# A change to a kernel

A Trainium2 kernel in raw Bass. Each change is traced through the code before it is run; then its result is given, and at the end why.

## The inputs

From the reference program:

~~~python
D_MODEL = 2048
BATCH = 1
SEQ = 256
DEPTH = 2
CHUNK = 64
N_MIXERS = 2
N_FOX = (DEPTH + 1) // 2
N_RWKV = DEPTH // 2
FOX_HEADS = 16
FOX_HEAD_DIM = D_MODEL // FOX_HEADS
Q_BLOCK = 128
RWKV_HEAD_DIM = 64
RWKV_HEADS = D_MODEL // RWKV_HEAD_DIM
DECAY_LORA = 96
AAA_LORA = 96
GATE_LORA = 256
D_FF = 5632
CONV_WIDTH = 3
NORM_EPS = 1e-6
GN_EPS = 64e-5
kernel_name = "hybrid_fox_rwkv7_convffn_adaln"
_drawn_inputs = setup_inputs
def setup_inputs(seed: int = 0) -> dict:
    key = jax.random.key(seed)
    ks = jax.random.split(key, 32)
    D, F, H, N = D_MODEL, D_FF, FOX_HEADS, RWKV_HEAD_DIM
    nrm = lambda k, shape, s: jax.random.normal(k, shape, jnp.float32) * s
    return {
        "x": nrm(ks[0], (BATCH, SEQ, D), 1.0),
        "c": nrm(ks[1], (BATCH, D), 1.0),
        "mod_w": nrm(ks[2], (DEPTH, D, 6 * D), 0.5 * D ** -0.5),
        "mod_b": nrm(ks[3], (DEPTH, 6 * D), 0.01),
        "norm_g": 1.0 + nrm(ks[4], (DEPTH, 4, D), 0.05),
        "fox_w_in": nrm(ks[5], (N_FOX, D, 3 * D + H), D ** -0.5),
        "fox_b_f": jax.random.uniform(ks[6], (N_FOX, H), jnp.float32, 1.0, 5.0),
        "fox_w_out": nrm(ks[7], (N_FOX, D, D), D ** -0.5),
        "rwkv_mu": jax.random.uniform(ks[8], (N_RWKV, 6, D), jnp.float32),
        "rwkv_w0": jax.random.uniform(ks[9], (N_RWKV, D), jnp.float32, -6.0, -1.0),
        "rwkv_w1": nrm(ks[10], (N_RWKV, D, DECAY_LORA), D ** -0.5),
        "rwkv_w2": nrm(ks[11], (N_RWKV, DECAY_LORA, D), 0.1 * DECAY_LORA ** -0.5),
        "rwkv_a0": nrm(ks[12], (N_RWKV, D), 0.1),
        "rwkv_a1": nrm(ks[13], (N_RWKV, D, AAA_LORA), D ** -0.5),
        "rwkv_a2": nrm(ks[14], (N_RWKV, AAA_LORA, D), 0.1 * AAA_LORA ** -0.5),
        "rwkv_g1": nrm(ks[15], (N_RWKV, D, GATE_LORA), D ** -0.5),
        "rwkv_g2": nrm(ks[16], (N_RWKV, GATE_LORA, D), GATE_LORA ** -0.5),
        "rwkv_k_k": 0.85 + nrm(ks[17], (N_RWKV, D), 0.05),
        "rwkv_k_a": 1.0 + nrm(ks[18], (N_RWKV, D), 0.05),
        "rwkv_r_k": nrm(ks[19], (N_RWKV, RWKV_HEADS, N), 0.1),
        "rwkv_w_r": nrm(ks[20], (N_RWKV, D, D), D ** -0.5),
        "rwkv_w_k": nrm(ks[21], (N_RWKV, D, D), D ** -0.5),
        "rwkv_w_v": nrm(ks[22], (N_RWKV, D, D), D ** -0.5),
        "rwkv_w_o": nrm(ks[23], (N_RWKV, D, D), D ** -0.5),
        "rwkv_gn_w": 1.0 + nrm(ks[24], (N_RWKV, D), 0.05),
        "rwkv_gn_b": nrm(ks[25], (N_RWKV, D), 0.01),
        "ffn_w_in": nrm(ks[26], (DEPTH, D, 2 * F), D ** -0.5),
        "ffn_conv_w": nrm(ks[27], (DEPTH, CONV_WIDTH, 2 * F), CONV_WIDTH ** -0.5),
        "ffn_conv_b": nrm(ks[28], (DEPTH, 2 * F), 0.01),
        "ffn_w_out": nrm(ks[29], (DEPTH, F, D), F ** -0.5),
    }
def setup_inputs(seed=0):
    import zlib
    import numpy as np
    out = dict(_drawn_inputs(seed))
    spreads = {}
    factors = {'rwkv_w1': 8.0,
     'rwkv_w2': 8.0,
     'rwkv_a0': 4.289,
     'rwkv_a1': 4.235,
     'rwkv_a2': 4.248,
     'rwkv_gn_w': 4.083,
     'rwkv_gn_b': 8.0,
     'ffn_conv_b': 8.0}
    for name, (base, spread) in spreads.items():
        noise = np.random.default_rng([zlib.crc32(name.encode()), seed]).standard_normal(out[name].shape)
        drawn = base * np.exp(spread * noise) if base else spread * noise
        out[name] = __import__('jax').numpy.asarray(drawn.astype(out[name].dtype))
    for name, factor in factors.items():
        out[name] = (out[name] * factor).astype(out[name].dtype)
    return out
~~~

## The kernel

This version passes the check below. Parts that the changes do not touch are left out, as marked.

~~~python
import math
from contextlib import ExitStack
import numpy as np
import concourse.bass as bass
from concourse import mybir
F32 = mybir.dt.float32
F32R = mybir.dt.float32r
I32 = mybir.dt.int32
ALU = mybir.AluOpType
ACT = mybir.ActivationFunctionType
AX_X = mybir.AxisListType.X
ds = bass.ds
P = 128
D = 2048
S = 256
FF = 5632
KT = D // P
FT = FF // P
TT = S // P
SLAB = 256
NSLAB = D // SLAB
HEADS = 16
LORA = 96
HD = 64
CH = S // HD
NR, NH = 4, 4
PIECE_KT = 4
NORM_EPS, GN_EPS = 1e-6, 64e-5
DECAY_RATE = -math.exp(-0.5)
# ... lines 30 to 35 stand in the diff
C_MU = 448
C_CONVW = 544
C_CONVB = C_CONVW + 6 * 2 * FT
C_ALL = C_CONVB + 2 * 2 * FT
MODT = 96
K_ID, K_ONE, K_BLK, K_I64, K_MBK, K_ML, K_EPS = 0, 128, 256, 384, 448, 576, 640
K_MAIN = 644
# ... lines 43 to 69 left out
class Phase:
    raw_count = weight_count = unit_count = 0
    ring_count = [0, 0]
    holder = {}
# ... lines 74 to 80 stand in the diff
        self.nw, self.units = pattern.count("W"), (len(pattern) - pattern.count("W")) // KT
        self.w_at = [k for k, c in enumerate(pattern) if c == "W"]
        self.m_at = [k for k, c in enumerate(pattern) if c != "W"]
# ... lines 84 to 113 left out
    def weight(self, i, w):
        return i * self.nw + (self.w0 + w + 1)
    def unit(self, i, u=0):
        return i * self.units + (self.unit0 + u + 1)
class Steps:
    def __init__(self, sem, names, first=""):
        self.sem, self.names, self.first, self.next = sem, names.split(), first.split(), 0
        assert len(set(self.names + self.first)) == len(self.names + self.first), names
    def inc(self, name):
        n = self.next - len(self.first)
        due = self.first[self.next] if n < 0 else self.names[n % len(self.names)]
        assert due == name, (due, name)
        self.next += 1
        return self.sem, 1
    def at(self, name, i=0):
        if name in self.first:
            return self.sem, self.first.index(name) + 1
        return self.sem, i * len(self.names) + (len(self.first) + self.names.index(name) + 1)
# ... lines 132 to 134 left out
def at_start(i, n):
    return isinstance(i, int) and i == 0 and n <= 0
def spread(w, m, kind="m"):
    out, given = "", 0
    for n in range(w):
        out += "W"
        while given < m * (n + 1) // w:
            out, given = out + kind, given + 1
    return out
# ... lines 144 to 151 stand in the diff
    ph_up[0] = Phase(UP_GROUPS, "WWWW" + spread(UP_GROUP * 8 - 6, KT, "M") + "WW", early=4)
    ph_up_rest = Phase(UP_ITERS - UP_GROUPS * UP_GROUP, "W" * 8)
    ph_down[0] = Phase(2, "WWWW" + spread(4 * DOWN_PIECES - 4, KT), early=4)
    ph_lora = Phase(1, "W" * 8, early=4)
    ph_rkv = [Phase(4, "W" * 8) for _ in range(3)]
    ph_chunk = Phase(8, "m" * (KT // 2), gemv=1)
# ... lines 158 to 165 stand in the diff
        def sem(name):
            return ctx.enter_context(nc.semaphore(name))
        top = nc.sbuf_usable_end
        base = (nc.sbuf_base + 31) // 32 * 32
        O_X = base
        O_XS = O_X + 4 * KT * S
        O_RAW = O_XS + 8 * KT * S
        O_HI = O_RAW + NR * 4096
        O_LO = O_HI + NH * 4096
        O_ACT = O_LO + NH * 4096
        O_SMALL = O_ACT + 8 * FT * S
        def at(name, offset, shape, dt=F32):
            n = 4
            for s in shape[1:]:
                n *= s
            return nc.alloc_sbuf_tensor_at(name, shape, dt, offset=offset), offset + n
        def take(region, name, shape, dt=F32):
            region[0] = (region[0] + 31) // 32 * 32
            t, region[0] = at(name, region[0], shape, dt)
            assert region[0] <= region[1], (name, region)
            return t
        x, _ = at("x", O_X, [P, KT, S])
        xs, _ = at("xs", O_XS, [P, KT, 2, S], F32R)
        y, _ = at("y", O_XS, [P, KT, S])
        sq, _ = at("sq", O_XS + 4 * KT * S, [P, KT, S])
        raw, _ = at("raw", O_RAW, [P, NR, 1024])
        whi, _ = at("whi", O_HI, [P, NH, 4, SLAB], F32R)
        wlo, _ = at("wlo", O_LO, [P, NH, 4, SLAB], F32R)
        act, _ = at("act", O_ACT, [P, FT, 2, S], F32R)
        small = [O_SMALL, top]
        col = take(small, "col", [P, C_ALL])
        con = take(small, "con", [P, K_MAIN])
        mod = take(small, "mod", [P, 2 * MODT])
# ... lines 199 to 216 stand in the diff
        fend = small[0]
        ub, e = at("ub", o_macc, [P, 4, S + 2])
        tb4, _ = at("tb4", o_macc, [P, 4, S])
        vb, e = at("vb", (e + 31) // 32 * 32, [P, 4, S])
        small[0] = max(small[0], e)
        r = [O_ACT, O_SMALL]
# ... lines 223 to 228 stand in the diff
        wfl = take(r, "wfl", [P, KT, HEADS], F32R)
        bf = take(r, "bf", [HEADS, 1])
        gz = take(r, "gz", [HEADS, S])
        ga = take(r, "ga", [HEADS, S])
        gb = take(r, "gb", [HEADS, S])
# ... lines 234 to 238 left out
        oner = take(r, "oner", [HEADS, P], F32R)
# ... lines 240 to 250 left out
        rk, _ = at("rk", O_ACT, [P, KT, 2, S])
        O_V = O_ACT + 8 * KT * S
        O_HB = O_V + 8 * KT * S
        vfm, _ = at("vfm", O_V, [P, KT, S])
# ... lines 255 to 263 left out
        xsb, _ = at("xsb", O_V, [P, KT, 2, S], F32R)
# ... lines 265 to 279 left out
        csum = take(r1, "csum", [P, 2 * CH * HD])
# ... lines 281 to 290 left out
        arb = [take(r3, f"arb{q}", [P, 2, CH, HD]) for q in range(2)]
        lw = take(r3, "lw", [P, 4, SLAB])
# ... lines 293 to 299 stand in the diff
        nr8 = take(r1, "nr8", [P, 8])
# ... lines 301 to 308 stand in the diff
        ps = [duo[b // 2][:, b % 2, :] for b in range(4)]
        ps += [ctx.enter_context(nc.psum_tensor(f"ps{b}", [P, 512], F32)) for b in range(4, 8)]
        pmod = ps[7]
        ident, ones, blk = (con[:, k:k + P] for k in (K_ID, K_ONE, K_BLK))
# ... lines 313 to 317 left out
        w_used = sem("w_used")
        mod_summed = sem("mod_summed")
        mod_written = sem("mod_written")
        gemv_used = sem("gemv_used")
        gemv_out = sem("gemv_out")
        const_in, c_in, rows_in, x_in, fox_in, lvl_in, lw_in, out_done = (
            sem(n) for n in ("const_in", "c_in", "rows_in", "x_in", "fox_in", "lvl_in", "lw_in", "out_done"))
        NROWS = 20
        def steps(name, names, first=""):
# ... lines 327 to 336 stand in the diff
        outp = [dict(a=steps(f"out{n}_a", "y sq"), g=steps(f"out{n}_g", "add"),
                     pe=steps(f"out{n}_pe", "sum"), root=steps(f"out{n}_root", "root"),
                     v=steps(f"out{n}_v", "gain rinv t0 t1 x0 t2 x1 t3 x2 x3"))
                for n in range(4)]
        fg_pe = steps("fg_pe", "z")
        fg_a = steps("fg_a", "hi e l")
        fg_v = steps("fg_v", "one lo z abs min ls neg nhi nlo")
# ... lines 344 to 347 left out
        up = [dict(a1=steps(f"up{n}_a1", "t0 t1 g"), a2=steps(f"up{n}_a2", "t0 t1 hi"),
                   s1=steps(f"up{n}_s1", "side"), s2=steps(f"up{n}_s2", "side"),
                   u1=steps(f"up{n}_u1", "u"), u2=steps(f"up{n}_u2", "u"),
# ... lines 351 to 357 stand in the diff
        hd_pe = steps("hd_pe", "lora lg n2 nx bon")
        hd_a = steps("hd_a", "sw0 sw1 sa0 sa1 nrm pc pinv gate")
        hd_v = steps("hd_v", "sig cs nmx nr nrc pend kkn r0 r1 kka bneg khat bonv")
# ... lines 361 to 375 left out
        mod_w = [feat(a["mod_w"][n]) for n in range(2)]
        fox_w_in, fox_w_out = feat(a["fox_w_in"][0]), feat(a["fox_w_out"][0])
# ... lines 378 to 404 left out
        def scaled_tile(t):
            return (vb if t // 4 % 2 else tb4)[:, t % 4, :]
        def shift_col(n, t):
# ... lines 408 to 414 stand in the diff
            def grouped(j):
                for s in range(UP_GROUP):
# ... lines 417 to 442 left out
        def _(sp):
            def piece(ph, i, k, src, n=None):
                slot = ph.raw(k)
                free = ph.freed(i, k)
                if not isinstance(free, int) or free > 0:
                    sp.wait_ge(raw_done, free)
                dst = slots[slot] if n is None else slots[slot][:, 0:n]
                if len(src.shape) == 3 and src.shape[1] > 1:
                    dst = dst.rearrange("p (k n) -> p k n", k=src.shape[1])
                elif len(src.shape) == 3:
                    dst = dst.rearrange("p (k n) -> p k n", k=1)
                sp.dma_start(dst, src).then_inc(raw_in[slot], 16)
            def stream(ph, i, wsrc, layer=0, tile0=0):
                w = m = 0
                cols = unit_cols.get(ph, 0)
                for k, c in enumerate(ph.pattern):
# ... lines 459 to 461 left out
                    else:
                        u, kt = divmod(m, KT)
                        at_col = i * (cols * ph.units) + (tile0 * P + u * cols)
                        piece(ph, i, k, mod_w[layer][:, kt:kt + 1, ds(at_col, cols)], cols)
                        m += 1
            def laps(n, body):
                body(0)
                with sp.Fori(1, n) as i:
# ... lines 470 to 485 stand in the diff
                    stream(ph, i, lambda w: wt[:, 4 * (w % per_slab):4 * (w % per_slab) + 4,
                                               ds(i * (4 * SLAB) + (w // per_slab) * SLAB, SLAB)], layer, tile0)
                laps(ph.iters, one)
            def up_pieces(n):
                def some(ph, lap0, per):
# ... lines 491 to 504 stand in the diff
                piece(ph_lora, 0, k, w1[:, 8 * k:8 * k + 8, :], 8 * LORA)
            for k in range(2):
# ... lines 507 to 513 left out
            sp.wait_ge(*norm[2]["a"].at("hi7"))
# ... lines 515 to 611 left out
        def _(sc):
            def hi(ph, i, w):
                k = ph.w_at[w]
                slot, half = ph.raw(k), ph.half(w)
                sc.wait_ge(raw_in[slot], ph.landed(i, k))
                if not at_start(i, ph.w0 + w + 1 - NH):
                    sc.wait_ge(w_used, ph.weight(i, w - NH))
                sc.activation(whi[:, half, :, :].rearrange("p k n -> p (k n)"), slots[slot],
                              ACT.Copy).then_inc(w_hi, 1)
            def hi_new(ph, i, w):
                if not (at_start(i, 0) and w < ph.early):
                    hi(ph, i, w)
            def early(ph, *pieces_):
                for w in pieces_:
                    if ph and w < ph.early:
                        hi(ph, 0, w)
            def laps(n, body):
                body(0, True)
                with sc.Fori(1, n) as i:
                    body(i, False)
            def x_squares(n, x_ready):
                s = norm[n]
                for g in groups:
                    sc.wait_ge(*x_ready(g))
                    sc.activation(sq[:, 4 * g:4 * g + 4, :], x[:, 4 * g:4 * g + 4, :], ACT.Square).then_inc(
# ... lines 637 to 649 stand in the diff
                def result(i, s):
                    slab = i * 4 + s
                    sc.wait_ge(w_used, ph.weight(i, (s + 1) * per_slab - 1))
                    src = ps[s][:, :].rearrange("p (m t) -> p m t", m=2)
# ... lines 654 to 696 left out
            assert n_rows == NROWS, n_rows
            sc.dma_start(wf[:, :, :], fox_w_in[:, :, 3 * D:3 * D + HEADS]).then_inc(fox_in, 16)
# ... lines 699 to 718 stand in the diff
                sc.wait_ge(*at_v.at("m11", a_))
# ... lines 720 to 724 left out
            def attn_hi(a_):
                sc.wait_ge(*at_pe.at("o", a_))
# ... lines 727 to 752 stand in the diff
            early(ph_fox_out, 1, 2)
# ... lines 754 to 756 left out
            def up_proj(n):
                s = up[n]
                def side(i, half):
                    sc.wait_ge(w_used, up_weight(n, i, 4 * half + 3))
# ... lines 761 to 813 left out
            def mixed_hi(m, g, buf):
                sc.wait_ge(*mix_sum.at("sum", g + 8 * m))
                sc.activation(mix_to(m)[:, ds(g * 2, 2), 0, :], mx[:, buf, :, :], ACT.Copy).then_inc(*mix_hi.inc("hi"))
            def mix(m):
                if m >= 2:
                    sc.wait_ge(w_used, mix_free(m))
                for g in range(9):
                    if g < 8:
                        if 8 * m + g >= 4:
                            sc.wait_ge(*mix_lo.at("lo", 8 * m + g - 4))
                        mixed_now(m, g, g % 4)
# ... lines 825 to 830 stand in the diff
                    (4, 4, ACT.Sigmoid, tg[:, :, :], ps[6][:, :].rearrange("p (m t) -> p m t", m=2)))):
# ... lines 832 to 836 left out
                ready = ph_lora.weight(0, w0_ + nw_ - 1)
                def lora_out(ready=ready, dst=dst, src=src, func=func, name=("tw", "ta", "tg")[j]):
                    sc.wait_ge(w_used, ready)
# ... lines 840 to 960 left out
        def _(v):
            def lo(ph, i, w):
                k = ph.w_at[w]
                slot, half = ph.raw(k), ph.half(w)
                v.wait_ge(w_hi, ph.weight(i, w))
                v.tensor_tensor(wlo[:, half, :, :].rearrange("p k n -> p (k n)"), slots[slot],
                                whi[:, half, :, :].rearrange("p k n -> p (k n)").bitcast(F32),
                                ALU.subtract).then_inc(raw_done, 1)
            def adaln(ph, i, m):
                k = ph.m_at[m]
                slot, cols = ph.raw(k), unit_cols[ph]
                u, kt = divmod(m, KT)
# ... lines 973 to 979 stand in the diff
                    v.tensor_scalar(part[:, 0:cols], slots[slot][:, 0:cols], cact[:, 0:1], None,
# ... lines 981 to 983 left out
                if kt == KT - 1 and not at_start(i, ph.unit0 + u):
                    v.wait_ge(mod_summed, ph.unit(i, u - 1))
                v.scalar_tensor_tensor(full[:, 0:cols] if kt == KT - 1 else part[:, 0:cols], slots[slot][:, 0:cols],
# ... lines 987 to 994 stand in the diff
                for c in ph.pattern:
                    if c == "W":
# ... lines 997 to 1006 left out
            def early(ph, *pieces_):
                for w in pieces_:
                    if ph and w < ph.early:
                        lo(ph, 0, w)
            def laps(n, body):
                body(0, True)
                with v.Fori(1, n) as i:
                    body(i, False)
            def x_root(n):
                s = norm[n]
                v.wait_ge(*s["a"].at("root"))
                v.reciprocal(rs[:, :], rs[:, :]).then_inc(*s["v"].inc("rinv"))
                v.wait_ge(*s["v"].at("rinv"))
            def x_norm(n):
# ... lines 1021 to 1027 stand in the diff
                v.wait_ge(*s["v"].at("gain"))
                for r_ in range(9):
                    if r_ < 8:
                        if r_ >= 4:
                            v.wait_ge(*(s["a"].at(f"hi{r_ - 4}") if n == 2 else s["v"].at(f"lo{r_ - 4}")))
# ... lines 1033 to 1035 left out
                        last.then_inc(*s["v"].inc(f"t{r_}"))
                    if r_ >= 1 and n != 2:
# ... lines 1038 to 1041 left out
                        last.then_inc(*s["v"].inc(f"lo{r_ - 1}"))
# ... lines 1043 to 1045 left out
                else:
                    v.wait_ge(*s["v"].at("lo7"))
            def gains(n):
# ... lines 1049 to 1055 stand in the diff
                o = outp[n]
                v.wait_ge(*o["root"].at("root"))
                v.reciprocal(rs[:, :], rs[:, :]).then_inc(*o["v"].inc("rinv"))
                v.wait_ge(*o["v"].at("rinv"))
# ... lines 1060 to 1077 left out
            v.tensor_scalar(cexp[:, :], cexp[:, :], 1.0, None, ALU.add).then_inc(*se_v.inc("csum"))
# ... lines 1079 to 1081 left out
            v.tensor_tensor(cact[:, :], cexp[:, :], ps[6][:, 0:KT], ALU.mult).then_inc(*se_v.inc("cact"))
            def columns():
                v.wait_ge(*se_pe.at("rows"))
                at_col = 0
# ... lines 1086 to 1088 left out
                assert at_col == C_ALL
                last.then_inc(*se_v.inc("cols"))
# ... lines 1091 to 1118 stand in the diff
                v.wait_ge(*fg_v.at("z"))
                v.scalar_tensor_tensor(ga[:, :], gz[:, :], -1.0, gz[:, :], ALU.mult, ALU.max).then_inc(
                    *fg_v.inc("abs"))
            def gate_second():
                v.wait_ge(*fg_a.at("l"))
                v.tensor_scalar(gz[:, :], gz[:, :], 0.0, None, ALU.min).then_inc(*fg_v.inc("min"))
                v.wait_ge(*fg_v.at("min"))
                v.tensor_tensor(ga[:, :], gb[:, :], gz[:, :], ALU.subtract).then_inc(*fg_v.inc("ls"))
                v.wait_ge(*fg_v.at("ls"))
# ... lines 1128 to 1134 left out
            def select(a_):
                for h in range(2):
                    for u, src in enumerate((neghi[:, :].bitcast(F32), neglo[:, :])):
                        v.tensor_scalar(nsel[:, h, u, :], src, con[0:HEADS, ds(a_ * 2 + (K_ID + h), 1)], None,
                                        ALU.mult).then_inc(*at_v.inc(f"sel{h}{u}"))
            def softmax_max(a_):
                v.wait_ge(*at_pe.at("s", a_))
                for h in range(2):
                    v.tensor_tensor(sm[:, h, :], ps[3 + h][:, 0:3 * P], causal[:, :], ALU.add).then_inc(
                        *at_v.inc(f"sm{h}"))
                for h in range(2):
                    v.wait_ge(*at_v.at(f"sm{h}", a_))
                    for t in range(2):
                        lo_, hi_ = (0, P) if t == 0 else (P, 3 * P)
                        v.tensor_reduce(nmax[:, h, t:t + 1], sm[:, h, lo_:hi_], AX_X, ALU.max,
                                        negate=True).then_inc(*at_v.inc(f"m{h}{t}"))
            def softmax_den(a_):
                v.wait_ge(*at_a.at("e11", a_))
                v.reciprocal(dinv[:, :, :], den[:, :, :]).then_inc(*at_v.inc("rd"))
                v.wait_ge(*at_v.at("rd", a_))
                for h in range(2):
                    for t in range(2):
                        part = ex[:, h, 0:P] if t == 0 else ex[:, h, P:3 * P]
                        v.tensor_scalar(part, part, dinv[:, h, t:t + 1], None, ALU.mult).then_inc(
                            *at_v.inc(f"d{h}{t}"))
            def probs_out(a_):
                v.wait_ge(*at_pe.at("t", a_))
                for h in range(2):
                    v.tensor_copy(pt[:, h, :], ps[5 + h][:, 0:3 * P]).then_inc(*at_v.inc(f"p{h}"))
            def attn_lo(a_):
                for h in range(2):
                    v.wait_ge(*at_a.at(f"hi{h}", a_))
# ... lines 1167 to 1186 stand in the diff
            attn_lo(7)
            early(ph_fox_out, 3)
            def out_proj(n, ph, following=None):
                def body(i, first):
                    per_slab = ph.nw // 4
                    hooks = {3 * per_slab + 6: lambda: adaln_out(ph, i, 0)} if ph.units == 2 else None
# ... lines 1193 to 1203 left out
            def up_proj(n):
# ... lines 1205 to 1248 left out
                v.wait_ge(*s["v2"].at("lo", UP_ITERS - 1))
            x_root(1)
# ... lines 1251 to 1256 stand in the diff
            v.wait_ge(*mix_zero.at("zero"))
            def mixed_sum(m, g, buf):
# ... lines 1259 to 1286 left out
                    def both(what):
                        for g in range(2):
                            what(4 + j, i * 2 + g, g)
# ... lines 1290 to 1299 left out
            v.tensor_scalar(hka[:, :], col[:, C_KA:C_KA + KT], 0.5, None, ALU.mult).then_inc(*pr_v.inc("hka"))
# ... lines 1301 to 1332 left out
                v.tensor_copy(pend[q][:, :, :], pcum[:, :, :, HD]).then_inc(*c_.inc("pend"))
# ... lines 1334 to 1369 left out
            def chunk_lap(i, q, prep=True, turn=True, ahead=True):
# ... lines 1371 to 1485 left out
                if turn:
                    v.wait_ge(*sc_a.at("hi", n_))
                    v.tensor_tensor(act[:, ds(n_ * 2, 2), 1, :], yc[:, :, :],
                                    act[:, ds(n_ * 2, 2), 0, :].bitcast(F32), ALU.subtract).then_inc(*sc_v.inc("lo"))
# ... lines 1490 to 1492 left out
            x_norm(3)
            up_proj(1)
# ... lines 1495 to 1503 stand in the diff
                        if ready and k % 2 == 0 and ready(2 * q + k // 2):
                            pe.wait_ge(*ready(2 * q + k // 2))
                        kt = PIECE_KT * q + k
# ... lines 1507 to 1584 left out
            pe.wait_ge(*se_v.at("cact"))
            for g in range(8):
                if g >= 3:
                    pe.wait_ge(*se_v.at(f"x{g - 3}"))
                for m in range(2):
                    for t in range(TT):
                        last = pe.transpose(ps[4 + g % 3][:, m * S + t * P:m * S + t * P + P],
# ... lines 1592 to 1600 stand in the diff
                pe.wait_ge(*at_v.at("sel11", a_))
                for h in range(2):
                    for t in range(2):
                        dst = ps[3 + h][:, 0:P] if t == 0 else ps[3 + h][:, P:3 * P]
# ... lines 1605 to 1617 left out
            def values(a_):
                pe.wait_ge(*at_v.at("p1", a_))
                pe.wait_ge(*fx_a.at("v", a_))
                for h in range(2):
                    pe.matmul(ps[3 + h][:, 0:S], vt_fox[:, 0, h * P:h * P + P], pt[:, h, 0:S], start=True, stop=False,
                              skip_group_check=True)
# ... lines 1624 to 1653 stand in the diff
            slab(ph_fox_out, 0, 0, 4, 0, act, only=(1,))
# ... lines 1655 to 1958 left out
~~~

## The check

Each version is built for the chip and then run in the instruction-level simulator with its race detector on. The run must end, and the outputs must be finite and agree with the reference within bounds. A version can fail by a data race, a semaphore race, a deadlock, NaN or inf, wrong values, a read of memory that it has not written, or a refusal by the build. The simulator fills memory that was never written with NaN and refuses most reads of bytes that still belong to an earlier tile.

## Change 1, to the kernel above

~~~diff
--- before.py
+++ after.py
@@ -30,6 +30,7 @@
 UP_ITERS = FF // SLAB
 DOWN_PIECES = FT // PIECE_KT
 UP_GROUP, UP_GROUPS = 3, 4
+FIRST_W_AT = (8, 10, 12)
 C_COND, C_W0, C_A0, C_KK, C_KA, C_RK, C_GNW, C_GNB = range(0, 128, 16)
 C_NORM = 128
 C_MODB = 256
@@ -74,7 +75,7 @@
     def __init__(self, iters, pattern, early=0, gemv=0):
         assert pattern[:early] == "W" * early and early <= NH
         self.early = early
-        assert pattern.count("W") % NH == 0 and (gemv or (len(pattern) - pattern.count("W")) % KT == 0)
+        assert (iters == 1 or pattern.count("W") % NH == 0) and (gemv or (len(pattern) - pattern.count("W")) % KT == 0)
         self.iters, self.pattern = iters, pattern
         self.raw0, self.w0, self.unit0 = Phase.raw_count, Phase.weight_count, Phase.unit_count
         self.ring0, self.held = list(Phase.ring_count), dict(Phase.holder)
@@ -144,8 +145,8 @@
 def trunk(nc, a, out):
     Phase.raw_count = Phase.weight_count = Phase.unit_count = 0
     Phase.ring_count, Phase.holder = [0, 0], {}
-    ph_mod = Phase(4, "Mm" * (KT // 2))
-    ph_fox = Phase(8, "WW" + spread(10, KT, "M"), early=2)
+    ph_first = Phase(1, "".join("Mm"[kt % 2] + ("W" if kt in FIRST_W_AT else "") for kt in range(KT)) * 4)
+    ph_fox = Phase(7, "WW" + spread(10, KT, "M"), early=2)
     ph_fox_out = Phase(2, "WWWW" + spread(12, KT, "M"), early=4)
     ph_up = [None, None]
     ph_down = [None, None]
@@ -158,8 +159,8 @@
     ph_rwkv_out = Phase(2, "WWWW" + spread(12, KT, "M"))
     ph_up[1] = Phase(UP_ITERS, "W" * 8, early=4)
     ph_down[1] = Phase(2, "WWWW" + spread(4 * DOWN_PIECES - 4, KT), early=4)
-    unit_cols = {ph_mod: 1024, ph_fox: 768, ph_fox_out: 1024, ph_up[0]: 512, ph_down[0]: 1024, ph_chunk: 512, ph_rwkv_out: 1024, ph_down[1]: 1024}
-    unit_tile0 = {ph_mod: 0, ph_fox: 32, ph_fox_out: 80, ph_up[0]: MODT, ph_down[0]: MODT + 16, ph_chunk: MODT + 32, ph_rwkv_out: MODT + 64,
+    unit_cols = {ph_first: 1024, ph_fox: 768, ph_fox_out: 1024, ph_up[0]: 768, ph_down[0]: 1024, ph_chunk: 512, ph_rwkv_out: 1024, ph_down[1]: 1024}
+    unit_tile0 = {ph_fox: 32, ph_fox_out: 74, ph_up[0]: 90, ph_down[0]: MODT + 16, ph_chunk: MODT + 32, ph_rwkv_out: MODT + 64,
                   ph_down[1]: MODT + 80}
     ctx = ExitStack()
     with ctx:
@@ -199,18 +200,17 @@
         cact = take(small, "cact", [P, KT])
         cexp = take(small, "cexp", [P, KT])
         ncol = take(small, "ncol", [P, KT])
-        hka = take(small, "hka", [P, KT])
-        hw0 = take(small, "hw0", [P, 2, KT])
-        omu = take(small, "omu", [P, 6 * KT])
         pcol = take(small, "pcol", [P, 4, 2])
         gain_in = take(small, "gain_in", [P, KT])
         gain_out = take(small, "gain_out", [P, KT])
         rs = take(small, "rs", [P, S])
         rtab = take(small, "rtab", [P, 1])
-        sqsum = take(small, "sqsum", [P, 2 * S])
+        o_sum_up = small[0] = (small[0] + 31) // 32 * 32
+        macc_up = take(small, "macc_up", [P, 768])
+        sqsum, _ = at("sqsum", o_sum_up, [P, 2 * S])
         o_macc = small[0] = (small[0] + 31) // 32 * 32
         o_mfin_up = small[0] = (small[0] + 31) // 32 * 32
-        mfin_up = take(small, "mfin_up", [P, 512])
+        mfin_up = take(small, "mfin_up", [P, 768])
         o_macc = small[0]
         macc = take(small, "macc", [P, 1024])
         mfin = take(small, "mfin", [P, 1024])
@@ -223,6 +223,8 @@
         xtok = take(r, "xtok", [P, TT, D])
         crow = take(r, "crow", [P, 13, P])
         ctok = take(r, "ctok", [KT, P])
+        tb8 = take(r, "tb8", [P, 8, S])
+        assert r[0] <= O_ACT + 8 * KT * S
         r = [O_ACT + 8 * KT * S, O_SMALL]
         wf = take(r, "wf", [P, KT, HEADS])
         wfh = take(r, "wfh", [P, KT, HEADS], F32R)
@@ -293,7 +295,11 @@
         yc = take(r3, "yc", U)
         sqy = take(r3, "sqy", U)
         ysb = take(r3, "ysb", U)
-        pend = [take(small, f"pend{q}", [P, 2, CH]) for q in range(2)]
+        r = [o_sum_up + 8 * S, o_sum_up + 4 * 768]
+        pend = [take(r, f"pend{q}", [P, 2, CH]) for q in range(2)]
+        hka = take(r, "hka", [P, KT])
+        hw0 = take(r, "hw0", [P, 2, KT])
+        omu = take(r, "omu", [P, 6 * KT])
         st = take(r1, "st", [P, 2, 2, HD])
         std = take(r1, "std", [P, 2, HD])
         cst = take(r1, "cst", [P, KT, 32])
@@ -301,8 +307,9 @@
         sd8 = take(r1, "sd8", [P, 8])
         nrb, _ = at("nrb", o_mfin_up, [P, 8, HD])
         sdb = take(r3, "sdb", [P, 8, HD])
-        rhs_s = take(small, "rhs_s", [P, 2, HD])
-        sa = take(small, "sa", [P, 2, HD])
+        rhs_s, _ = at("rhs_s", o_mfin_up + 4 * 8 * HD, [P, 2, HD])
+        sa, e = at("sa", o_mfin_up + 4 * 10 * HD, [P, 2, HD])
+        assert e <= o_mfin_up + 4 * 768
         r = [O_ACT, O_SMALL]
         xout = take(r, "xout", [P, TT, D])
         duo = [ctx.enter_context(nc.psum_tensor(f"ps{b}{b + 1}", [P, 2, 512], F32)) for b in (0, 2)]
@@ -327,10 +334,11 @@
             return Steps(sem(name), names, first)
         groups = range(4)
         se_pe = steps("se_pe", "c rows x0 x1 x2 x3 x4 x5 x6 x7")
-        se_v = steps("se_v", "csum ce cact cols ncol omu x0 x1 x2 x3 x4 x5 x6 x7")
+        se_v = steps("se_v", "csum ce cact cols ncol x0 x1 x2 x3 x4 x5 x6 x7")
         se_a = steps("se_a", "cexp")
-        norm = [dict(v=steps(f"norm{n}_v", "rinv gain " + (
+        norm = [dict(v=steps(f"norm{n}_v", ("rinv " if n == 0 else "rinv gain ") + (
                          " ".join(f"t{r}" for r in range(8)) if n == 2 else
+                         " ".join(f"gain{u} t{2 * u} t{2 * u + 1} lo{2 * u} lo{2 * u + 1}" for u in groups) if n == 0 else
                          "t0 " + " ".join(f"t{r + 1} lo{r}" for r in range(7)) + " lo7")),
                      a=steps(f"norm{n}_a", "sq0 sq1 sq2 sq3 root " + " ".join(f"hi{r}" for r in range(8))),
                      pe=steps(f"norm{n}_pe", "sum")) for n in range(4)]
@@ -351,7 +359,7 @@
                    v1=steps(f"up{n}_v1", "p0 p1 c0 c1"), v2=steps(f"up{n}_v2", "p0 p1 c0 c1 prod lo"),
                    z=steps(f"up{n}_z", "zero")) for n in range(2)]
         lo_a = steps("lo_a", "tw ta tg")
-        mix_zero = steps("mix_zero", "zero")
+        mix_zero = steps("mix_zero", "omu zero")
         mix_now, mix_sum, mix_hi, mix_lo = (steps(f"mix_{n}", n) for n in ("now", "sum", "hi", "lo"))
         rk_a = [steps(f"rk_a{n}", "s0 s1") for n in range(3)]
         rk_v = [steps(f"rk_v{n}", "s0 s1") for n in range(3)]
@@ -408,7 +416,7 @@
             k = MODT * (n // 2) + 3 * KT * (n % 2) + t
             return mod[:, k:k + 1]
         def sums(ph):
-            return (sqsum, mfin_up) if ph is ph_up[0] else (macc, mfin)
+            return (macc_up, mfin_up) if ph is ph_up[0] else (macc, mfin)
         def up_weight(n, i, w):
             return i * 8 + (ph_up[n].w0 + w + 1)
         def up_laps(engine, n, body):
@@ -470,16 +478,22 @@
                     body(i)
             sp.dma_start(con[:, :], a["consts"][:, 0:K_MAIN]).then_inc(const_in, 16)
             sp.dma_start(ctok[:, :], rows(a["c"][0])).then_inc(c_in, 16)
-            def mod_piece(i, k):
-                piece(ph_mod, i, k, mod_w[0][:, k:k + 1, ds(i * 1024, 1024)], 1024)
-            for k in range(KT):
-                mod_piece(0, k)
-            with sp.Fori(1, ph_mod.iters) as i:
-                for k in range(KT):
-                    mod_piece(i, k)
+            def first_pieces():
+                m = w = 0
+                for k, c in enumerate(ph_first.pattern):
+                    if c == "W":
+                        u, part = divmod(w, 3)
+                        piece(ph_first, 0, k, fox_w_in[:, 4 * u:4 * u + 4, part * D:part * D + SLAB])
+                        w += 1
+                    else:
+                        u, kt = divmod(m, KT)
+                        piece(ph_first, 0, k, mod_w[0][:, kt, 0:2 * D].rearrange("p (b n) -> p b n", b=2)[
+                            :, :, u * 512:(u + 1) * 512])
+                        m += 1
+            first_pieces()
             def fox_pieces(i):
                 stream(ph_fox, i, lambda w: fox_w_in[:, 4 * (w % 4):4 * (w % 4) + 4,
-                                                     ds(i * SLAB + (w // 4) * D, SLAB)], 0, 32)
+                                                     ds(i * SLAB + (SLAB + (w // 4) * D), SLAB)], 0, 32)
             laps(ph_fox.iters, fox_pieces)
             def out_pieces(ph, wt, per_slab, layer=0, tile0=0):
                 def one(i):
@@ -491,14 +505,14 @@
                     def one(i):
                         stream(ph, i, lambda w: w_up[n][:, 4 * (w % 4):4 * (w % 4) + 4,
                                                         ds(i * (per * SLAB) + ((lap0 + w // 8) * SLAB + (w // 4 % 2) * FF),
-                                                           SLAB)], 1, 0)
+                                                           SLAB)], *((0, 90) if at_start(i, 0) else (1, -6)))
                     laps(ph.iters, one)
                 if n:
                     some(ph_up[1], 0, 1)
                     return
                 some(ph_up[0], 0, UP_GROUP)
                 some(ph_up_rest, UP_GROUPS * UP_GROUP, 1)
-            out_pieces(ph_fox_out, fox_w_out, 4, 0, 80)
+            out_pieces(ph_fox_out, fox_w_out, 4, 0, 74)
             up_pieces(0)
             out_pieces(ph_down[0], w_down[0], DOWN_PIECES, 1, 16)
             for k in range(2):
@@ -637,13 +651,13 @@
                         *s["a"].inc(f"sq{g}"))
                 sc.wait_ge(*s["pe"].at("sum"))
                 sc.activation(rs[:, :], ps[3][:, 0:S], ACT.Sqrt, bias=eps[0], scale=1.0 / D).then_inc(*s["a"].inc("root"))
-            def x_hi(n):
+            def x_hi(n, which=range(8)):
                 s = norm[n]
-                for r_ in range(8):
+                for r_ in which:
                     sc.wait_ge(*s["v"].at(f"t{r_}"))
                     for t in range(2 * r_, 2 * r_ + 2):
                         dst = hb[:, t, 1:S + 1] if n == 2 else xs[:, t, 0, :]
-                        last = sc.activation(dst, scaled_tile(t), ACT.Identity, bias=shift_col(n, t))
+                        last = sc.activation(dst, tb8[:, t % 8, :] if n == 0 else scaled_tile(t), ACT.Identity, bias=shift_col(n, t))
                     last.then_inc(*s["a"].inc(f"hi{r_}"))
             def out_proj(n, ph, per_slab, following=None):
                 o = outp[n]
@@ -699,20 +713,24 @@
             sc.dma_start(bf[:, :], a["fox_b_f"].rearrange("o h -> h o")).then_inc(fox_in, 16)
             sc.dma_start(causal[:, :], a["consts"][:, K_CAUSAL:K_CAUSAL + 3 * P]).then_inc(fox_in, 16)
             x_squares(0, lambda g: se_v.at(f"x{2 * g + 1}"))
-            early(ph_fox, 0, 1)
-            x_hi(0)
             sc.wait_ge(fox_in, 48)
             sc.activation(wfh[:, :, :], wf[:, :, :], ACT.Copy).then_inc(*fg_a.inc("hi"))
+            for u in groups:
+                for part in range(3):
+                    hi(ph_first, 0, 3 * u + part)
+                x_hi(0, (2 * u, 2 * u + 1))
+            def fox_used(i, part):
+                return ph_first.weight(0, 9 + part) if at_start(i, 0) else ph_fox.weight(i - 1, 4 * part + 3)
             def fox_q(i):
-                sc.wait_ge(w_used, ph_fox.weight(i, 3))
+                sc.wait_ge(w_used, fox_used(i, 0))
                 sc.activation(qf[:, :, :], ps[0][:, :].rearrange("p (m t) -> p m t", m=2), ACT.Copy,
                               scale=float(P) ** -0.5).then_inc(*fx_a.inc("q"))
             def fox_k(i):
-                sc.wait_ge(w_used, ph_fox.weight(i, 7))
+                sc.wait_ge(w_used, fox_used(i, 1))
                 sc.activation(kf[:, :, :], ps[1][:, :].rearrange("p (m t) -> p m t", m=2),
                               ACT.Copy).then_inc(*fx_a.inc("k"))
             def fox_v(i):
-                sc.wait_ge(w_used, ph_fox.weight(i, 11))
+                sc.wait_ge(w_used, fox_used(i, 2))
                 sc.activation(vt_fox[:, :, :], ps[2][:, :].rearrange("p (m t) -> p m t", m=2),
                               ACT.Copy).then_inc(*fx_a.inc("v"))
             def softmax_exp(a_):
@@ -727,26 +745,30 @@
                 for h in range(2):
                     sc.activation(act[:, ds(a_ * 2 + h, 1), 0, :].rearrange("p a s -> p (a s)"), ps[3 + h][:, 0:S],
                                   ACT.Copy).then_inc(*at_a.inc(f"hi{h}"))
+            early(ph_fox, 0)
+            sc.wait_ge(*fg_v.at("abs"))
+            sc.activation(gb[:, :], ga[:, :], ACT.Exp, scale=-1.0).then_inc(*fg_a.inc("e"))
+            sc.wait_ge(*fg_a.at("e"))
+            sc.activation(gb[:, :], gb[:, :], ACT.Ln, bias=con[0:HEADS, K_ONE:K_ONE + 1]).then_inc(*fg_a.inc("l"))
+            early(ph_fox, 1)
+            fox_q(0)
+            fox_k(0)
             def fox_body(i, first):
                 for w in range(12):
-                    hi_new(ph_fox, i, w)
-                    if w == 2 and not first:
+                    hi_new(ph_fox, i - 1, w)
+                    if w == 2:
                         softmax_exp(i - 1)
-                    if w == 3 and not first:
+                    if w == 3:
                         fox_v(i - 1)
                     if w == 7:
                         fox_q(i)
-                        if first:
-                            sc.wait_ge(*fg_v.at("abs"))
-                            sc.activation(gb[:, :], ga[:, :], ACT.Exp, scale=-1.0).then_inc(*fg_a.inc("e"))
-                            sc.wait_ge(*fg_a.at("e"))
-                            sc.activation(gb[:, :], gb[:, :], ACT.Ln, bias=con[0:HEADS, K_ONE:K_ONE + 1]).then_inc(
-                                *fg_a.inc("l"))
-                    if w == 10 and not first:
+                    if w == 10:
                         attn_hi(i - 1)
                     if w == 11:
                         fox_k(i)
-            laps(8, fox_body)
+            fox_body(1, True)
+            with sc.Fori(2, 8) as i:
+                fox_body(i, False)
             early(ph_fox_out, 0)
             softmax_exp(7)
             fox_v(7)
@@ -825,6 +847,7 @@
                     if g:
                         mixed_hi(m, g - 1, (g - 1) % 4)
             sc.wait_ge(*norm[2]["a"].at("hi7"))
+            sc.wait_ge(*mix_zero.at("omu"))
             for j, (w0_, nw_, func, dst, src) in enumerate((
                     (0, 2, ACT.Tanh, tw[:, :], ps[4][0:LORA, 0:S]),
                     (2, 2, ACT.Copy, ta[:, :], ps[5][0:LORA, 0:S]),
@@ -973,7 +996,7 @@
                 part, full = sums(ph)
                 v.wait_ge(raw_in[slot], ph.landed(i, k))
                 if kt == 0:
-                    if ph is ph_mod:
+                    if ph is ph_first:
                         v.wait_ge(*se_v.at("cact"))
                     if not at_start(i, ph.raw0 + k):
                         v.wait_ge(raw_done, ph.done(i, k - 1))
@@ -987,8 +1010,15 @@
                                        cact[:, kt:kt + 1], part[:, 0:cols], ALU.mult, ALU.add).then_inc(raw_done, 1)
             def adaln_out(ph, i, u=0):
                 n = unit_cols[ph] // P
+                v.wait_ge(mod_summed, ph.unit(i, u))
+                if ph is ph_first:
+                    def both(at_col):
+                        return at_col.rearrange("p (b t) -> p b t", b=2)
+                    v.tensor_tensor(both(mod[:, 0:2 * KT])[:, :, 4 * u:4 * u + 4], both(pmod[:, 0:n]),
+                                    both(col[:, C_MODB:C_MODB + 2 * KT])[:, :, 4 * u:4 * u + 4],
+                                    ALU.add).then_inc(mod_written, 1)
+                    return
                 t = i * (n * ph.units) + (unit_tile0[ph] + u * n)
-                v.wait_ge(mod_summed, ph.unit(i, u))
                 v.tensor_tensor(mod[:, ds(t, n)], pmod[:, 0:n], col[:, ds(t + C_MODB, n)], ALU.add).then_inc(mod_written, 1)
             def pieces(ph, i, hooks=None, w0=0, n=None):
                 w, m, last = -w0, 0, n or ph.nw
@@ -1021,7 +1051,7 @@
                 s = norm[n]
                 layer, which = divmod(n, 2)
                 scale = MODT * layer + 3 * KT * which + KT
-                v.wait_ge(mod_written, (ph_mod.unit(3), ph_fox.unit(7), ph_down[0].unit(1), ph_rwkv_out.unit(1))[n])
+                v.wait_ge(mod_written, (None, ph_fox_out.unit(1), ph_down[0].unit(1), ph_rwkv_out.unit(1))[n])
                 v.scalar_tensor_tensor(gain_in[:, :], mod[:, scale:scale + KT], 1.0,
                                        col[:, C_NORM + 64 * layer + 32 * which:C_NORM + 64 * layer + 32 * which + KT],
                                        ALU.add, ALU.mult).then_inc(*s["v"].inc("gain"))
@@ -1049,7 +1079,7 @@
                 layer, which = divmod(n, 2)
                 gt = MODT * layer + 3 * KT * which + 2 * KT
                 g0 = C_NORM + 64 * layer + 32 * which + KT
-                v.wait_ge(mod_written, (ph_fox.unit(7), ph_fox_out.unit(1), ph_chunk.unit(7), ph_down[1].unit(1))[n])
+                v.wait_ge(mod_written, (ph_fox.unit(6), ph_up[0].unit(0), ph_chunk.unit(7), ph_down[1].unit(1))[n])
                 v.tensor_tensor(gain_out[:, :], mod[:, gt:gt + KT], col[:, g0:g0 + KT], ALU.mult).then_inc(
                     *outp[n]["v"].inc("gain"))
             def residual(n, following):
@@ -1091,28 +1121,58 @@
                 v.wait_ge(*se_v.at("cols"))
                 v.tensor_scalar(ncol[:, :], col[:, C_KA:C_KA + KT], -1.0, 1.0, ALU.mult, ALU.add).then_inc(
                     *se_v.inc("ncol"))
-                v.tensor_scalar(omu[:, :], col[:, C_MU:C_MU + 6 * KT], -1.0, 1.0, ALU.mult, ALU.add).then_inc(
-                    *se_v.inc("omu"))
             def x_in_tiles(g):
                 v.wait_ge(*se_pe.at(f"x{g}"))
                 v.tensor_copy(x[:, 2 * g:2 * g + 2, :], ps[4 + g % 3][:, :].rearrange("p (m t) -> p m t", m=2)).then_inc(
                     *se_v.inc(f"x{g}"))
-            def mod_body(i, first):
-                for m in range(KT):
-                    if first and m == KT // 2 - 1:
+            def first_scaled(u):
+                s = norm[0]
+                v.wait_ge(mod_written, ph_first.unit(0, u))
+                part = slice(4 * u, 4 * u + 4)
+                v.scalar_tensor_tensor(gain_in[:, part], mod[:, KT + 4 * u:KT + 4 * u + 4], 1.0,
+                                       col[:, C_NORM + 4 * u:C_NORM + 4 * u + 4],
+                                       ALU.add, ALU.mult).then_inc(*s["v"].inc(f"gain{u}"))
+                v.wait_ge(*s["v"].at(f"gain{u}"))
+                for r_ in (2 * u, 2 * u + 1):
+                    if r_ >= 4:
+                        v.wait_ge(*s["v"].at(f"lo{r_ - 4}"))
+                    for t in range(2 * r_, 2 * r_ + 2):
+                        last = v.scalar_tensor_tensor(tb8[:, t % 8, :], x[:, t, :], gain_in[:, t:t + 1], rs[:, :],
+                                                      ALU.mult, ALU.mult)
+                    last.then_inc(*s["v"].inc(f"t{r_}"))
+            def first_lo(u):
+                s = norm[0]
+                for r_ in (2 * u, 2 * u + 1):
+                    v.wait_ge(*s["a"].at(f"hi{r_}"))
+                    for t in range(2 * r_, 2 * r_ + 2):
+                        last = v.scalar_tensor_tensor(xs[:, t, 1, :], tb8[:, t % 8, :], shift_col(0, t),
+                                                      xs[:, t, 0, :].bitcast(F32), ALU.add, ALU.subtract)
+                    last.then_inc(*s["v"].inc(f"lo{r_}"))
+            def gate_weights():
+                v.tensor_copy(oner[:, :], ones[0:HEADS, :]).then_inc(*fg_v.inc("one"))
+                v.wait_ge(*fg_a.at("hi"))
+                v.tensor_tensor(wfl[:, :, :], wf[:, :, :], wfh[:, :, :].bitcast(F32), ALU.subtract).then_inc(
+                    *fg_v.inc("lo"))
+            for u in groups:
+                for kt in range(KT):
+                    if u == 0 and kt == KT // 2 - 1:
                         columns()
-                    if first and m >= KT // 2:
-                        x_in_tiles(m - KT // 2)
-                    adaln(ph_mod, i, m)
-                adaln_out(ph_mod, i)
-                if first:
-                    x_root(0)
-            laps(4, mod_body)
-            early(ph_fox, 0, 1)
-            x_norm(0)
-            v.tensor_copy(oner[:, :], ones[0:HEADS, :]).then_inc(*fg_v.inc("one"))
-            v.wait_ge(*fg_a.at("hi"))
-            v.tensor_tensor(wfl[:, :, :], wf[:, :, :], wfh[:, :, :].bitcast(F32), ALU.subtract).then_inc(*fg_v.inc("lo"))
+                    if u == 0 and kt >= KT // 2:
+                        x_in_tiles(kt - KT // 2)
+                    if u and kt == 2:
+                        adaln_out(ph_first, 0, u - 1)
+                        if u == 1:
+                            x_root(0)
+                            gate_weights()
+                        first_scaled(u - 1)
+                    if u and kt == 5:
+                        first_lo(u - 1)
+                    adaln(ph_first, 0, KT * u + kt)
+                    if kt in FIRST_W_AT:
+                        lo(ph_first, 0, 3 * u + FIRST_W_AT.index(kt))
+            adaln_out(ph_first, 0, 3)
+            first_scaled(3)
+            first_lo(3)
             def gate_first():
                 v.wait_ge(*fg_pe.at("z"))
                 v.tensor_scalar(gz[:, :], ps[3][0:HEADS, 0:S], bf[:, 0:1], None, ALU.add).then_inc(*fg_v.inc("z"))
@@ -1167,20 +1227,26 @@
                     v.tensor_tensor(act[:, ds(a_ * 2 + h, 1), 1, :].rearrange("p a s -> p (a s)"), ps[3 + h][:, 0:S],
                                     act[:, ds(a_ * 2 + h, 1), 0, :].rearrange("p a s -> p (a s)").bitcast(F32),
                                     ALU.subtract).then_inc(*at_v.inc(f"lo{h}"))
+            early(ph_fox, 0)
+            gate_first()
+            gate_second()
+            early(ph_fox, 1)
+            v.wait_ge(*fg_v.at("nlo"))
+            select(0)
             def fox_body(i, first):
-                if first:
-                    pieces(ph_fox, i, {5: gate_first, 7: gate_second})
-                    v.wait_ge(*fg_v.at("nlo"))
-                else:
-                    pieces(ph_fox, i, {1: lambda: softmax_max(i - 1), 2: lambda: softmax_den(i - 1),
-                                       3: lambda: adaln_out(ph_fox, i - 1), 5: lambda: probs_out(i - 1),
-                                       9: lambda: attn_lo(i - 1)})
+                hooks = {1: lambda: softmax_max(i - 1), 2: lambda: softmax_den(i - 1),
+                         5: lambda: probs_out(i - 1), 9: lambda: attn_lo(i - 1)}
+                if not first:
+                    hooks[3] = lambda: adaln_out(ph_fox, i - 2)
+                pieces(ph_fox, i - 1, hooks)
                 select(i)
-            laps(8, fox_body)
+            fox_body(1, True)
+            with v.Fori(2, 8) as i:
+                fox_body(i, False)
             softmax_max(7)
             early(ph_fox_out, 0)
             softmax_den(7)
-            adaln_out(ph_fox, 7)
+            adaln_out(ph_fox, 6)
             early(ph_fox_out, 1)
             probs_out(7)
             early(ph_fox_out, 2)
@@ -1251,6 +1317,8 @@
             x_norm(1)
             up_proj(0)
             out_proj(1, ph_down[0], ph_lora)
+            v.tensor_scalar(omu[:, :], col[:, C_MU:C_MU + 6 * KT], -1.0, 1.0, ALU.mult, ALU.add).then_inc(
+                *mix_zero.inc("omu"))
             x_root(2)
             x_norm(2)
             v.memset(hb[:, :, 0:1], 0.0).then_inc(*mix_zero.inc("zero"))
@@ -1495,9 +1563,9 @@
             out_proj(3, ph_down[1])
         @block.tensor
         def _(pe):
-            def slab(ph, i, w0_, n, bank, src, tokens=False, ready=None, only=None):
+            def slab(ph, i, w0_, n, bank, src, tokens=False, ready=None, only=None, step=1):
                 for q in range(n) if only is None else only:
-                    w = w0_ + q
+                    w = w0_ + step * q
                     half = ph.half(w)
                     pe.wait_ge(raw_done, ph.done(i, ph.w_at[w]))
                     for k in range(PIECE_KT):
@@ -1592,9 +1660,6 @@
                                             xtok[:, t, (2 * g + m) * P:(2 * g + m) * P + P], ident)
                 last.then_inc(*se_pe.inc(f"x{g}"))
             x_sum(0)
-            adaln_sum(ph_mod, 0)
-            with pe.Fori(1, 4) as i:
-                adaln_sum(ph_mod, i)
             def scores(a_):
                 pe.wait_ge(*fx_a.at("k", a_))
                 pe.wait_ge(*fg_v.at("one"))
@@ -1624,30 +1689,28 @@
                     last = pe.matmul(ps[3 + h][:, P:S], vt_fox[:, 1, h * P:h * P + P], pt[:, h, S:3 * P],
                                      start=False, stop=True, skip_group_check=True)
                 last.then_inc(*at_pe.inc("o"))
-            def gate_logits():
-                pe.wait_ge(*norm[0]["v"].at("lo7"))
+            def gate_logits(u):
                 pe.wait_ge(*fg_v.at("lo"))
-                for kt in range(KT):
+                for kt in range(4 * u, 4 * u + 4):
                     for h, (s_, w_) in enumerate(((0, wfh), (1, wfh), (0, wfl))):
                         last = pe.matmul(ps[3][0:HEADS, 0:S], w_[:, kt, :], xs[:, kt, s_, :],
                                          start=kt == 0 and h == 0, stop=kt == KT - 1 and h == 2)
-                last.then_inc(*fg_pe.inc("z"))
-            def ready0(r_):
-                return norm[0]["v"].at(f"lo{r_}")
-            pe.wait_ge(fox_in, 48)
-            slab(ph_fox, 0, 0, 4, 0, xs, ready=ready0)
-            gate_logits()
-            slab(ph_fox, 0, 4, 4, 1, xs)
-            slab(ph_fox, 0, 8, 4, 2, xs, tokens=True)
-            adaln_sum(ph_fox, 0)
+                if u == 3:
+                    last.then_inc(*fg_pe.inc("z"))
+            for u in groups:
+                adaln_sum(ph_first, 0, u)
+                pe.wait_ge(*norm[0]["v"].at(f"lo{2 * u + 1}"))
+                gate_logits(u)
+                for part in range(3):
+                    slab(ph_first, 0, part, 4, part, xs, tokens=part == 2, only=(u,), step=3)
             with pe.Fori(1, 8) as i:
                 scores(i - 1)
-                slab(ph_fox, i, 0, 4, 0, xs)
+                slab(ph_fox, i - 1, 0, 4, 0, xs)
                 probs(i - 1)
-                slab(ph_fox, i, 4, 4, 1, xs)
+                slab(ph_fox, i - 1, 4, 4, 1, xs)
                 values(i - 1)
-                slab(ph_fox, i, 8, 4, 2, xs, tokens=True)
-                adaln_sum(ph_fox, i)
+                slab(ph_fox, i - 1, 8, 4, 2, xs, tokens=True)
+                adaln_sum(ph_fox, i - 1)
             scores(7)
             slab(ph_fox_out, 0, 0, 4, 0, act, only=(0,))
             probs(7)
~~~

### Trace

1. Hunks in order.
- Constants: `FIRST_W_AT = (8, 10, 12)`. The Phase assert is relaxed for one-iteration phases.
- Phases: `ph_mod` (4 laps) becomes `ph_first` (1 lap, 4 units, 12 W). `ph_fox` has 7 laps. `ph_up[0]` unit is 768 columns. Tile starts are 32, 74 and 90.
- SBUF: `macc_up` (aliasing `sqsum`) and `mfin_up` have 768 columns. `tb8` sits in the act region. `pend`, `hka`, `hw0`, `omu` move behind `sqsum`; `rhs_s`, `sa` move behind `nrb`.
- Steps: `omu` moves from `se_v` to `mix_zero`; `norm0_v` is reordered.
- sp: `first_pieces`, fox columns shifted by SLAB, up layer and tile per lap.
- Scalar: `x_hi` in pairs, fox loop peeled at 1, `fox_used`.
- Vector: `first_scaled`, `first_lo`, `gate_weights`, new waits on `mod_written`, peeled loop.
- PE: `step=3` slabs, gate logits in four parts (ps[3]), slabs in ps[0..2], sums in ps[7].

2. Phase shape. The pattern is 19 characters four times: 64 m/M and 12 W, so `units` = 4 and 12 % 4 = 0. `ph_fox` then starts at w0 = 12 with half 0. The emission order at kt=8 is `adaln` then `lo`, matching "M" then "W", so `raw_done` counts pattern order.

3. Does every modulation tile get computed? `ph_first` unit u writes tiles 4u..4u+3 and 16+4u..16+4u+3. The source is `[P,2,512]` and fills a 1024 slot through the `k=2` rearrange. Bias and pmod use the same split. Fox: 7 × 6 tiles, 32..73. Fox_out: 2 × 8, 74..89. Up lap 0: layer 0, 90..95. Lap 1: `i*768 - 768` = 0, written at tile 96. Laps 2 and 3 reach MODT+17. Tiles MODT+16 and +17 are computed again by `ph_down[0]` from the same columns; both writes come from vector and have equal values. The weights and `t = i*6 + 90` agree at laps 0, 1 and 3.

4. Are the consumers waiting long enough? `x_norm(1)` uses 48..79 and waits for fox_out unit 1 (through 89). `gains(0)` uses 32..47 and waits for fox unit 6. `gains(1)` uses 80..95 and waits for up unit 0. Could that last wait precede the up phase on vector and hang? The call is left out; `gains(3)` waits on `ph_down[1].unit(1)`, made by out_proj(3)'s own pieces, so that call must follow the laps of out_proj(3), while `gains(1)` is called in out_proj(1), which vector runs after `up_proj(0)`. By then up unit 0 has been written.

5. `tb8` space: xtok 16384 + crow 6656 + ctok 512 + tb8 8192 = 31744, below 8·16·256 = 32768, so the assert holds. Reuse: `first_scaled(2)` overwrites tiles 0..3 and waits `lo0`, `lo1`; each followed a wait on `hi0`, `hi1`, so both readers are done. Act tiles written later by attn_hi come after PE `o`, far behind `lo7`.

6. Steps order of `norm0_v`: `x_root(0)` gives rinv at u=1, kt=2; then gain0 t0 t1; at kt=5 lo0 lo1. For u=3 the tail calls give gain3 t6 t7 lo6 lo7. Names match. `fg_v`: one, lo from `gate_weights`, then z, abs, min and the rest. `fg_a`: hi, e, l. `se_v` goes cols, ncol, x0: matched.

7. Hang in the first phase? The scalar order is hi0-2, x_hi 0,1, hi3-5, x_hi 2,3, hi6-8, and so on. hi4 waits `w_used` 1, from the slab u=0, which needs lo1 at vector u=1 kt=5. That needs x_hi(0,1), issued before hi3. hi7 waits 4, slab u=1 part 0, needing lo3 at u=2 kt=5, with x_hi(2,3) before hi6. hi10 waits 7, slab u=2, needing lo5 at u=3 kt=5. Vector meets its W at kt=8, after kt=5, each time. `fg_a` hi is issued before the scalar loop, so `gate_weights` cannot block it. No cycle.

8. PE sums: `adaln_sum(u)` goes first, and vector's `adaln_out(u-1)` waits `mod_summed` = u. The write of `mfin` at kt=15 also waits unit u-1. Fox unit 0 sees unit0 = 4 after `adaln_out(ph_first, 0, 3)`. The body of `adaln_sum` is left out; it is called with a unit index here.

9. PSUM. The gate group in ps[3] stays open while ps[0..2] and ps[7] are written. By the Trainium skill's PSUM page a `first_mm` clears only its own bank, and these are other banks. The ps[3] read by Sqrt ended before `root`, which gates lo1, which PE awaits. Slabs with `step=3` use w = part + 3q, so `w_used` rises 1..12 in (u, part) order. The start rule inside `slab` is left out; q still runs 0..3 per bank.

10. Transition. `fox_q(0)` waits weight(0,9) = 10, `fox_k(0)` 11, `fox_v(0)` 12. `fox_q(1)` waits `ph_fox.weight(0,3)`. At the end `fox_v(7)` waits `ph_fox.weight(6,11)`. Vector `early(ph_fox, 1)` needs scalar's second early, after e and l. Those need abs, which `gate_first` gives before it; `gate_second` waits l. PE scores(0) needs sel11 from `select(0)`. Body 1 skips W0 and W1 as early, then scalar hi2 and `softmax_exp(0)` meet vector's hooks at 1 and 2. Closed. Bank reuse: `scores` waits k, which follows q, freeing ps[0] and ps[1]; `values` waits v, freeing ps[2].

11. PE's removed `fox_in` wait: the gate reads wfh and wfl through `fg_v` lo, itself after `fg_a` hi after `fox_in` 48. Vector reads bf and causal after the same chain.

12. Aliases behind sqsum: 2048..3072 holds 32+32+64+128+384 = 640 bytes. `macc_up` covers them only in `ph_up[0]`. `omu` is now written after out_proj(1), and scalar waits `mix_zero` omu. The writers of hw0 are left out; hka is written in the projection part, later. `rhs_s`, `sa` end at 2560+512 = 3072 = 4·768, beyond nrb's 2048. `mfin_up` is finished by then.

13. Do the "m" slots collide with live xs? The slot placement is left out. `ph_down` streams "m" while act is the source and y and sq fill all of xs, so the slots lie in neither xs nor act. The `tb4`/`vb` clash with macc/mfin, live in this phase, is avoided by `tb8`. Permanent growth ahead of `o_macc` is 2048 − 576 = 1472 bytes, and 1088 come out later; the total cannot be formed.

14. Weighing: no fault was found on printed lines. The riskiest new access is `tb8` overwritten while scalar may still read it, closed by `v.wait_ge(*s["v"].at(f"lo{r_ - 4}"))` behind the wait on `hi`. What remains is hidden slot placement and SBUF space. The forecast is that the version passes.

Verdict before the run: it passes the check (chance of passing: 77 in 100).

### Result

The version deadlocked.

~~~text
DeadlockException: Deadlock detected!
simulate(): machine quiescent with 57 timeline(s) still parked — deadlock:
  core 0 I-10712: parked on SemWait { wait: SyncWait { sync_type: semaphore, id: 124, ant_name: Some("se_v"), wait_mode: sem_ge_imm, wait_value: Some(7), wait_reg: None }, receive_overhead_ns: 29 }
  core 0 I-10732: p
~~~

## Trying a fix

A wait for `se_v` >= 7 never ends; the message is cut inside its second entry. In "csum ce cact cols ncol x0 x1 ..." count 7 is `x1`. Scalar waits for it in the first turn of `x_squares(0, ...)`, and PE at g = 4 of the transposes; the message names no engine. Vector copies `x0` at u = 0, kt = 8, then runs `lo(ph_first, 0, 0)`, which waits for `w_hi` 1. Change 1 placed scalar's `hi(ph_first, 0, 3 * u + part)` after `x_squares`, while `FIRST_W_AT` puts that piece before kt = 9, where `x1` is copied: a cycle. Pieces 1 and 2, at kt = 10 and 12, would close the same one through `x3` and `x5`. A repair must issue scalar's first three `hi` before `x_squares`; this keeps the piece order shared with sp and vector.

~~~diff
--- before.py
+++ after.py
@@ -713,10 +713,13 @@
             sc.dma_start(bf[:, :], a["fox_b_f"].rearrange("o h -> h o")).then_inc(fox_in, 16)
             sc.dma_start(causal[:, :], a["consts"][:, K_CAUSAL:K_CAUSAL + 3 * P]).then_inc(fox_in, 16)
+            for part in range(3):
+                hi(ph_first, 0, part)
             x_squares(0, lambda g: se_v.at(f"x{2 * g + 1}"))
             sc.wait_ge(fox_in, 48)
             sc.activation(wfh[:, :, :], wf[:, :, :], ACT.Copy).then_inc(*fg_a.inc("hi"))
             for u in groups:
-                for part in range(3):
-                    hi(ph_first, 0, 3 * u + part)
+                if u:
+                    for part in range(3):
+                        hi(ph_first, 0, 3 * u + part)
                 x_hi(0, (2 * u, 2 * u + 1))
             def fox_used(i, part):
~~~

Pieces 0 to 2 need no `w_used`, since NH is 4, so scalar waits only for their loads. Those depend on slots freed by vector, which needs nothing from `x_squares` before `x_root(0)` at u = 1. The squares, root and `fg_a` hi then follow in time, and `w_hi` still counts 1 to 12 in order. No space changes. The remaining risk is a later fault that this stop hid, in left-out slot placement, buffer aliases or the peeled loop; it lowers an otherwise firm expectation of a pass. Chance of passing: 80 in 100.

The patched version passed the check.

The run confirms that the three early `hi` calls end the stop and that nothing behind it fails; the patched version was not run on a chip. It cures the fault. Squares of group 0, ready after `x1`, now wait behind the third piece; `hi` 0 to 2 interleaved with the square groups would avoid that. So the try's "must" is too strong: it is enough that `hi` 0 comes before the wait for `x1`, `hi` 1 before the one for `x3` and `hi` 2 before the one for `x5`. The forecast's "needs nothing from `x_squares` before `x_root(0)`" is false: `adaln_out(ph_first, 0, 0)` waits for `adaln_sum`, which PE issues after `x_sum(0)`, the sum over the squares (its body is left out). That wait stands at u = 1, after the `lo` of pieces 0 to 2, so it does not hold up the three early `hi` calls.

## Why change 1 failed

An engine waits in its own program order, so two waits on two engines close a cycle when the increment that each one needs is issued by the other engine behind that other engine's own wait. The rule comes from the code. The former kernel had no W in `ph_mod`; vector's first `lo` followed `laps(4, mod_body)`, by which time all eight `x_in_tiles` were done. A chip would hang too, since the Trainium skill's page on debugging hangs names unsatisfiable semaphore waits as a cause; not run.

The trace in hindsight. Step 7 went wrong. It says "Vector meets its W at kt=8, after kt=5, each time", and starts scalar's order at "hi0-2". The hook is `if u and kt == 5`, so unit 0 has none, and unit 0 was never walked. The step also dropped what scalar issues before `hi(ph_first, 0, 0)`: `x_squares(0, ...)`, whose waits go up to `x7`. Vector supplies these through `if u == 0 and kt >= KT // 2: x_in_tiles(kt - KT // 2)`, that is from `kt` 8 to 15. Setting the two printed lists side by side would have shown it.

"No cycle" was therefore claimed from units 1 to 3 only. Step 6 checked that the `se_v` names match in order, which says nothing about what another engine needs between them. Step 14's pass rested on step 7 and ranked `tb8`, slot placement and SBUF space as the risks; the patched version passed without touching any of them. The byte sums in steps 5, 12 and 13 hold on recount.

To carry over. When a change moves a cross-engine producer-consumer pair earlier into a loop, walk the first trip too, with everything each engine issues before its half of the pair. Check that no wait ahead of the producer's increment is fed, directly or through a third engine, by work that the consumer issues only after its own wait.
